# A change to a kernel

A Trainium2 kernel in raw Bass. Each change is traced through the code before it is run; then its result is given, and at the end why.

## The inputs

From the reference program:

~~~python
D_MODEL = 1024
BATCH = 1
SEQ = 512
DEPTH = 2
N_MIXERS = 2
N_A = (DEPTH + 1) // 2
N_B = DEPTH // 2
A_HEADS = 16
A_KV_HEADS = 4
A_GROUP = A_HEADS // A_KV_HEADS
A_HEAD_DIM = 64
A_QKV = A_HEADS * A_HEAD_DIM + 2 * A_KV_HEADS * A_HEAD_DIM
WINDOW = 128
BLK = 128
B_HEADS = 16
Q_LORA = 384
KV_LORA = 256
NOPE_DIM = 64
ROPE_DIM = 32
V_DIM = 64
B_IN = Q_LORA + KV_LORA + ROPE_DIM
ROPE_THETA = 10000.0
D_FF = int(math.ceil(8 * D_MODEL / 3 / 256) * 256)
EPS = 1e-6
NEG = -1e30
kernel_name = "hybrid_swa_sink_alibi_mla_swiglu_encoder"
_drawn_inputs = setup_inputs
def setup_inputs(seed: int = 0) -> dict:
    key = jax.random.key(seed)
    ks = jax.random.split(key, 20)
    def w(k, shape, fan_in):
        return jax.random.normal(k, shape, jnp.float32) * (fan_in ** -0.5)
    def gain(k, shape):
        return 1.0 + 0.02 * jax.random.normal(k, shape, jnp.float32)
    x = jax.random.normal(ks[0], (BATCH, SEQ, D_MODEL), jnp.float32)
    offset = jax.random.randint(ks[1], (BATCH, 1), 0, 1024, dtype=jnp.int32)
    positions = offset + jnp.arange(SEQ, dtype=jnp.int32)[None, :]
    return {
        "x": x,
        "positions": positions,
        "norm_mix": gain(ks[2], (DEPTH, D_MODEL)),
        "norm_ffn": gain(ks[3], (DEPTH, D_MODEL)),
        "a_w_qkv": w(ks[4], (N_A, D_MODEL, A_QKV), D_MODEL),
        "a_sink": 0.5 * jax.random.normal(ks[5], (N_A, A_HEADS), jnp.float32),
        "a_w_o": w(ks[6], (N_A, A_HEADS * A_HEAD_DIM, D_MODEL), A_HEADS * A_HEAD_DIM),
        "b_w_in": w(ks[7], (N_B, D_MODEL, B_IN), D_MODEL),
        "b_g_q": gain(ks[8], (N_B, Q_LORA)),
        "b_g_kv": gain(ks[9], (N_B, KV_LORA)),
        "b_w_uq": w(ks[10], (N_B, Q_LORA, B_HEADS * (NOPE_DIM + ROPE_DIM)), Q_LORA),
        "b_w_ukv": w(ks[11], (N_B, KV_LORA, B_HEADS * (NOPE_DIM + V_DIM)), KV_LORA),
        "b_w_o": w(ks[12], (N_B, B_HEADS * V_DIM, D_MODEL), B_HEADS * V_DIM),
        "ffn_w_gu": w(ks[13], (DEPTH, D_MODEL, 2 * D_FF), D_MODEL),
        "ffn_w_down": w(ks[14], (DEPTH, D_FF, D_MODEL), D_FF),
        "final_norm": gain(ks[15], (D_MODEL,)),
    }
def setup_inputs(seed=0):
    import zlib
    import numpy as np
    out = dict(_drawn_inputs(seed))
    spreads = {}
    factors = {'norm_mix': 5.948,
     'norm_ffn': 2.866,
     'a_sink': 5.193,
     'b_g_q': 8.0,
     'b_g_kv': 8.0,
     'final_norm': 2.86}
    for name, (base, spread) in spreads.items():
        noise = np.random.default_rng([zlib.crc32(name.encode()), seed]).standard_normal(out[name].shape)
        drawn = base * np.exp(spread * noise) if base else spread * noise
        out[name] = __import__('jax').numpy.asarray(drawn.astype(out[name].dtype))
    for name, factor in factors.items():
        out[name] = (out[name] * factor).astype(out[name].dtype)
    return out
~~~

## The kernel

This version passes the check below. Parts that the changes do not touch are left out, as marked.

~~~python
from contextlib import ExitStack
import numpy as np
import concourse.bass as bass
from concourse import mybir
F32 = mybir.dt.float32
F32R = mybir.dt.float32r
I32 = mybir.dt.int32
ALU = mybir.AluOpType
ACT = mybir.ActivationFunctionType
AX_X = mybir.AxisListType.X
P = 128
D = 1024
KD = D // P
T = 512
NT = T // P
HEADS = 16
GROUPS = 4
HG = HEADS // GROUPS
HD = 64
WINDOW = 128
QL, KVL, ROPE, NOPE = 384, 256, 32, 64
B_IN = QL + KVL + ROPE
QK = NOPE + ROPE
# ... lines 24 to 26 left out
EPS = 1e-6
# ... lines 28 to 30 left out
C_K, C_V, C_Q, C_WOA = 0, 2, 4, 12
C_FFN0 = C_WOA + KD
C_HALF = 2 * HALF + KD
# ... lines 34 to 38 left out
W_COLS = KD * P
W_DOWN = HALF * P
W_LAT = 2 * B_IN
W_UQ = QL // P * HG * QK
W_UKV = KVL // P * HG * 2 * HD
U_K, U_Q, U_WOA = 0, 2, 10
U_FFN0 = U_WOA + KD
U_B = U_FFN0 + 2 * C_HALF
U_BG = 8
U_WOB = U_B + U_BG * GROUPS
# ... lines 49 to 56 left out
T_FIN = T_B + B_TG * GROUPS - HG
O_NORM0, O_A = 0, 1
# ... lines 59 to 65 stand in the diff
ROUND = 12582912.0
TAB_STEPS = 21
def two_pi_parts():
    rest, parts = 2.0 * np.pi, []
    for _ in range(4):
        m, e = np.frexp(rest)
        part = float(np.ldexp(np.floor(m * 2048.0), int(e) - 11))
        parts.append(part)
        rest -= part
    return parts
def build(nc, x, positions, norm_mix, norm_ffn, a_w_qkv, a_sink, a_w_o, b_w_in, b_g_q, b_g_kv,
          b_w_uq, b_w_ukv, b_w_o, ffn_w_gu, ffn_w_down, final_norm, out):
    ctx = ExitStack()
    with ctx:
# ... lines 80 to 85 left out
        def tile(name, shape, dtype=F32):
            t, place["at"] = tile_at(name, shape, dtype, place["at"])
            return t
        def region(start, specs):
            tiles, at = [], start
            for name, shape, dtype in specs:
                t, at = tile_at(name, shape, dtype, at)
                tiles.append(t)
            return tiles
        h = tile("h", [P, KD, T])
        x_hi = tile("x_hi", [P, KD, T], F32R)
        x_lo = tile("x_lo", [P, KD, T], F32R)
# ... lines 98 to 101 left out
        scratch = place["at"]
# ... lines 103 to 105 left out
        w_lo = [tile(f"w_lo{s}", [P, SLOT], F32R) for s in range(2)]
        ident = tile("ident", [P, P])
# ... lines 108 to 113 stand in the diff
        eps = tile("eps", [P, 1])
        par_all = tile("par_all", [P, GROUPS, 2 * HG])
# ... lines 116 to 119 left out
        cos_n = tile("cos_n", [P, NT, ROPE])
        sin_n = tile("sin_n", [P, NT, ROPE])
        x_start = ot_start - 2 * 4 * KD * T
        x_n, sq0, ss0, ss0_hi, ss0_lo = region(ot_start, [
            ("x_n", [P, NT, D], F32), ("sq0", [P, 2, T], F32), ("ss0", [P, T], F32),
            ("ss0_hi", [P, T], F32R), ("ss0_lo", [P, T], F32R)])
        (q_tmp, aq_hi, aq_lo, k_dup, kp_hi, kp_lo, v_all, av_hi, av_lo, near, bias, s_a, apt_hi, apt_lo) = \
            region(scratch, [
                ("q_tmp", [P, T], F32), ("aq_hi", [P, 2, T], F32R), ("aq_lo", [P, 2, T], F32R),
                ("k_dup", [P, GROUPS, T], F32), ("kp_hi", [P, 2, T], F32R), ("kp_lo", [P, 2, T], F32R),
                ("v_all", [P, NT, GROUPS * HD], F32),
                ("av_hi", [P, NT, 3 * HD], F32R), ("av_lo", [P, NT, 3 * HD], F32R),
# ... lines 132 to 140 stand in the diff
            ("gate_t", [P, T], F32), ("gate_s", [P, T], F32), ("hid", [P, T], F32)])
        sq1, ss1, ss1_hi, ss1_lo, h_fin, g_fin = region(scratch + 24 * 1024, [
# ... lines 143 to 157 left out
        lat, lat_sq = region(scratch + 54 * 1024, [("lat", [P, NT, B_IN], F32), ("lat_sq", [P, QL], F32)])
        banks = [ctx.enter_context(nc.psum_tensor(f"bank{i}", [P, T], F32)) for i in range(8)]
# ... lines 160 to 166 stand in the diff
        w_ready = sem("w_ready")
        w_used = sem("w_used")
        pool_consts = sem("pool_consts")
        vec_consts = sem("vec_consts")
        near_p = sem("near_p")
        near_v = sem("near_v")
        tab_v = sem("tab_v")
        tab_a = sem("tab_a")
        proj_done = sem("proj_done")
        proj_free = sem("proj_free")
        pt_done = sem("pt_done")
        pt_hi_ready = sem("pt_hi_ready")
        pt_free = sem("pt_free")
# ... lines 180 to 183 left out
        o_free = sem("o_free")
        x_hi_ready = sem("x_hi_ready")
        x_ready = sem("x_ready")
        sq_ready = sem("sq_ready")
        ss_ready = sem("ss_ready")
# ... lines 189 to 197 stand in the diff
        kp_hi_ready = sem("kp_hi_ready")
        kp_ready = sem("kp_ready")
# ... lines 200 to 222 left out
        def wait(eng, s, value):
            eng.wait_ge(s, value)
            if not isinstance(value, int):
                eng.nop(nofuse=True)
        def f(ap):
            return ap.bitcast(F32)
        def raw_part(s, cols, kv):
            w = w_raw[s][:, 0:cols]
            return w if not kv else w.rearrange("p (b c d) -> p b c d", c=2, d=HD)
        def split_part(w, s, cols, kv):
# ... lines 233 to 252 stand in the diff
        gu_v = [ffn_w_gu[i].rearrange("(k p) (j n) -> p k j n", p=P, n=P) for i in range(2)]
        down_v = [ffn_w_down[i].rearrange("(k p) (m n) -> p k m n", p=P, n=P) for i in range(2)]
# ... lines 255 to 259 left out
        def _(sp):
            def load(c2, s, src, cols):
                if not (isinstance(c2, int) and c2 == 0):
                    wait(sp, w_ready, 2 * c2 + s - 1)
                dst = w_raw[s][:, 0:src.shape[1] * cols].rearrange("p (k n) -> p k n", n=cols)
                sp.dma_start(dst, src).then_inc(w_in[s], 16)
# ... lines 266 to 276 stand in the diff
            sp.dma_start(sink_in[:], a_sink[0].partition_broadcast(P)).then_inc(small_in, 16)
            sp.dma_start(pos_k[:], positions[0].partition_broadcast(P)).then_inc(small_in, 16)
# ... lines 279 to 287 left out
            def load_ffn(layer, c0):
                for half in range(2):
                    c2 = c0 // 2 + half * C_HALF // 2
# ... lines 291 to 293 left out
                    with sp.Fori(0, KD // 2) as i:
                        for s in range(2):
# ... lines 296 to 301 stand in the diff
            with sp.Fori(0, GROUPS) as g:
                load(C_B // 2 + g, 0, uq_v[:, :, g, :], HG * QK)
                load(C_B // 2 + g, 1, ukv_v[:, :, g, :], HG * 2 * HD)
            load_wo(1, C_WOB)
            sp.wait_ge(w_used, C_WOB + 1)
# ... lines 307 to 315 left out
        def _(pool):
            def w_split_hi(c2, s, cols, kv=False):
                wait(pool, w_in[s], 16 * c2 + 16)
                if not (isinstance(c2, int) and c2 == 0):
                    wait(pool, w_used, 2 * c2 + s - 1)
                pool.tensor_scalar(split_part(w_hi, s, cols, kv), raw_part(s, cols, kv), 1.0, 1.0, ALU.mult, ALU.mult) \
                    .then_inc(w_hi_ready, 1)
            def sum_squares(n, m, b, first=False):
                wait(pool, sq_ready, n.base + m + 1)
                if first:
                    if n.number:
                        pool.wait_ge(sslo_ready, n.number)
                    pool.tensor_scalar(n.ss[:], n.sq[:, b, :], 1.0, 1.0, ALU.mult, ALU.mult).then_inc(ss_ready, 1)
                else:
                    wait(pool, ss_ready, n.base + m)
                    pool.tensor_tensor(n.ss[:], n.ss[:], n.sq[:, b, :], ALU.add).then_inc(ss_ready, 1)
            pool.memset(ident[:], 0.0).then_inc(pool_consts, 1)
            pool.wait_ge(pool_consts, 1)
            pool.affine_select(out=ident[:], in_=ident[:], compare_op=ALU.not_equal, fill=1.0, base=0,
                               pattern=[[-1, P]], channel_multiplier=1).then_inc(pool_consts, 1)
# ... lines 336 to 356 stand in the diff
                view = near[:, qb, 0:nk * P]
                pool.wait_ge(near_v, 2 * qb + 2)
                pool.affine_select(out=view, in_=view, compare_op=ALU.is_ge, fill=MASKED, base=WINDOW - gap,
                                   pattern=[[-1, nk * P]], channel_multiplier=1).then_inc(near_p, 1)
# ... lines 361 to 367 stand in the diff
            pool.wait_ge(pool_consts, 2 + HEADS)
            pool.wait_ge(vec_consts, 7)
            def a_group(g):
# ... lines 371 to 373 left out
                wait(pool, pt_done, T_A + A_TG * g)
# ... lines 375 to 407 left out
            def ffn_half(layer, half, n, next_cols):
                c2 = ((C_FFN0, C_FFN1)[layer] + half * C_HALF) // 2
                j0 = (2 * layer + half) * HALF
                def hidden(j, cols):
                    w_split_hi(c2 + j + 1, 0, cols)
                    wait(pool, silu_ready, j0 + j + 1)
                    pool.tensor_tensor(gate_s[:], gate_s[:], rs_t[:], ALU.mult).then_inc(silu_rs_ready, 1)
                    w_split_hi(c2 + j + 1, 1, cols)
                with pool.Fori(0, HALF - 1) as j:
                    hidden(j, W_COLS)
                hidden(HALF - 1, W_DOWN)
                def pair(i, cols, first=False):
                    for s in range(2):
                        if cols:
                            w_split_hi(c2 + HALF + 1 + i, s, cols)
                        if n is not None:
                            sum_squares(n, 2 * i + s, s, first=first and s == 0)
                pair(0, W_DOWN, first=True)
                with pool.Fori(1, KD // 2 - 1) as i:
                    pair(i, W_DOWN)
# ... lines 428 to 433 stand in the diff
            w_split_hi(C_B // 2, 0, W_UQ)
            w_split_hi(C_B // 2, 1, W_UKV, kv=True)
# ... lines 436 to 457 left out
        def _(act):
            def split_x(n, m, b, src=None):
                src = h[:, m, :] if src is None else src
                wait(act, n.block_sem, n.block_base + m + 1)
# ... lines 462 to 464 left out
                if n.number or not isinstance(m, int):
                    wait(act, ss_ready, n.base + m - 1)
                act.activation(n.sq[:, b, :], src, ACT.Square).then_inc(sq_ready, 1)
# ... lines 468 to 486 stand in the diff
            for t in range(NT):
                act.activation(v_all[:, t, :], banks[t][:, 0:GROUPS * HD], ACT.Copy, scale=rs_n[:, 2 * t:2 * t + 1]) \
# ... lines 489 to 500 left out
            def a_q_hi(g, i, first=False):
                if not first:
                    wait(act, s_done, 16 * g)
                wait(act, proj_free, U_Q + 2 * g + i + 1)
                act.activation(aq_hi[:, i, :], q_tmp[:], ACT.Copy).then_inc(q_hi_ready, 1)
            act.wait_ge(k_dup_ready, 6)
            act.wait_ge(proj_free, U_Q)
            a_k_hi(0, first=True)
            a_q_hi(0, 0, first=True)
# ... lines 510 to 518 stand in the diff
                    if u == 0:
# ... lines 520 to 567 left out
            def ffn_half(layer, half, n):
                u0 = (U_FFN0, U_FFN1)[layer] + half * C_HALF
                j0 = (2 * layer + half) * HALF
                with act.Fori(0, HALF) as j:
                    wait(act, proj_free, u0 + 2 * j + 1)
                    act.activation(gate_s[:], gate_t[:], ACT.Silu).then_inc(silu_ready, 1)
                    wait(act, proj_free, u0 + 2 * j + 2)
                    act.activation(f_hi[:, j, :], hid[:], ACT.Copy).then_inc(f_hi_ready, 1)
                if n is not None:
                    with act.Fori(0, KD // 2) as i:
                        for s in range(2):
                            split_x(n, 2 * i + s, s, h_fin[:, s, :] if n.gain is None else None)
# ... lines 580 to 587 stand in the diff
            act.wait_ge(lat_ready, 2 * NT)
# ... lines 589 to 595 left out
            for i, width in enumerate((QL, KVL)):
                act.activation(lat_stat[:, 1, i * NT:(i + 1) * NT], lat_stat[:, 0, i * NT:(i + 1) * NT], ACT.Sqrt,
                               scale=1.0 / width, bias=eps[:, 0:1]).then_inc(lrms_ready, 1)
# ... lines 599 to 688 left out
            b_group(GROUPS - 1, True)
# ... lines 690 to 696 stand in the diff
                    .then_inc(out_ready[1], 1)
        @block.tensor
        def _(pe):
            def product(o, lh, ll, rh, rl, start, stop):
                pe.matmul(o, ll, rh, start=start, stop=False)
                pe.matmul(o, lh, rl, start=False, stop=False)
                return pe.matmul(o, lh, rh, start=False, stop=stop)
            def w_block(s, cols, k):
                return w_hi[s][:, k * cols:(k + 1) * cols], w_lo[s][:, k * cols:(k + 1) * cols]
            def project(c2, s, unit, unit_base, src_hi, src_lo, blocks=KD, ready=None):
                pe.wait_ge(w_ready, 2 * c2 + s + 1)
                if not (isinstance(unit_base, int) and unit + unit_base < 2):
                    pe.wait_ge(proj_free, unit_base + unit - 1)
                for k in range(blocks):
                    if ready is not None:
                        pe.wait_ge(*ready(k))
                    wh, wl = w_block(s, P, k)
                    last = product(banks[6 + unit % 2][:], wh, wl, src_hi[:, k, :], src_lo[:, k, :],
                                   k == 0, k == blocks - 1)
# ... lines 716 to 733 stand in the diff
                for t in range(NT):
                    if m == 0:
# ... lines 736 to 747 stand in the diff
                    for k in range(4):
                        wh, wl = w_block(s, GROUPS * HD, k)
                        xk = (4 * s + k, slice(t * P, (t + 1) * P))
# ... lines 751 to 756 stand in the diff
            a_q(0, 1)
# ... lines 758 to 817 left out
            def wo_phase(c0, u0, o_count):
                pe.wait_ge(o_free, o_count)
# ... lines 820 to 822 left out
            def ffn_half(layer, half, n, fin=None):
                c2 = ((C_FFN0, C_FFN1)[layer] + half * C_HALF) // 2
# ... lines 825 to 835 stand in the diff
                def down(i, s, first=False):
                    project(c2 + HALF + i, s, s, u0 + 2 * HALF + 2 * i, f_hi, f_lo, blocks=HALF,
                            ready=(lambda k: (f_ready, j0 + k + 1)) if first else None)
                def turn(m0, s):
                    pe.wait_ge(proj_free, U_DOWN1 + m0 + s + 1)
                    pe.wait_ge(pt_free, T_FIN + m0 + s - 1)
# ... lines 842 to 862 left out
            for c in range(4):
                pe.wait_ge(w_ready, C_LAT + c + 1)
                for t in range(NT):
                    for kk in range(2):
# ... lines 867 to 869 left out
                        wh, wl = w_block(c % 2, B_IN, kk)
# ... lines 871 to 1002 left out
        def _(dve):
            def w_split_lo(c2, s, cols, kv=False):
                wait(dve, w_hi_ready, 2 * c2 + s + 1)
                dve.tensor_tensor(split_part(w_lo, s, cols, kv), raw_part(s, cols, kv), f(split_part(w_hi, s, cols, kv)),
                                  ALU.subtract) \
                    .then_inc(w_ready, 1)
            def split_x_lo(n, m):
                wait(dve, x_hi_ready, n.base + m + 1)
                dve.scalar_tensor_tensor(x_lo[:, m, :], h[:, m, :], gains[:, n.gain, m, :], f(x_hi[:, m, :]),
                                         ALU.mult, ALU.subtract).then_inc(x_ready, 1)
# ... lines 1013 to 1041 stand in the diff
                view = near[:, qb, 0:nk * P]
# ... lines 1043 to 1072 stand in the diff
                    rows = slice(a * HD, (a + 1) * HD)
                    for b in range(2):
                        ins = dve.tensor_tensor(k_dup[b * HD:(b + 1) * HD, 2 * m + a, :], banks[6 + m][rows, :],
                                                rs_t[rows, :], ALU.mult)
                        if a == 1 and b == 1:
# ... lines 1078 to 1087 stand in the diff
                    wait(dve, kp_hi_ready, 2 * g + b + 1)
                    dve.tensor_tensor(kp_lo[rows, b, :], k_dup[rows, g, :], f(kp_hi[rows, b, :]), ALU.subtract) \
# ... lines 1090 to 1095 left out
            def a_q_out(g, i, first=False):
# ... lines 1097 to 1099 left out
                dve.scalar_tensor_tensor(q_tmp[:], banks[6 + i][:], HD ** -0.5, rs_t[:], ALU.mult, ALU.mult) \
                    .then_inc(proj_free, 1)
            def a_q_lo(g, i):
                wait(dve, q_hi_ready, 2 * g + i + 1)
                dve.tensor_tensor(aq_lo[:, i, :], q_tmp[:], f(aq_hi[:, i, :]), ALU.subtract).then_inc(q_ready, 1)
            a_k_lo(0)
            for i in range(2):
# ... lines 1107 to 1118 stand in the diff
                wait(dve, exp_ready, count)
                dve.reciprocal(stat[:, 2, u % 8:u % 8 + 1], stat[:, 1, u % 8:u % 8 + 1]).then_inc(rsum_ready, 1)
# ... lines 1121 to 1187 left out
            def add_to_h(c, bank_s, m, used, dst=None):
                wait(dve, w_used, used)
                dst = h[:, m, :] if dst is None else dst
                dve.tensor_tensor(dst, h[:, m, :], banks[6 + bank_s][:], ALU.add).then_inc(proj_free, 1)
            def wo_phase(n, c0):
                with dve.Fori(0, KD // 2) as i:
                    for s in range(2):
                        w_split_lo(c0 // 2 + 1 + i, s, W_COLS)
# ... lines 1196 to 1208 stand in the diff
                    dve.tensor_tensor(gate_t[:], banks[6][:], rs_t[:], ALU.mult).then_inc(proj_free, 1)
                    w_split_lo(c2 + j + 1, 1, cols)
                    wait(dve, w_used, 2 * c2 + 2 * j + 2)
                    wait(dve, silu_rs_ready, j0 + j + 1)
                    if not (isinstance(j, int) and j0 + j == 0):
                        wait(dve, f_ready, j0 + j)
# ... lines 1215 to 1224 stand in the diff
                                      g_fin[:, m, :].unsqueeze(1).to_broadcast([P, NT, P]), ALU.mult) \
                        .then_inc(pt_free, 1)
# ... lines 1227 to 1244 left out
                pair(KD // 2 - 1, next_cols)
                if n is not None:
# ... lines 1247 to 1260 stand in the diff
            w_split_lo(C_B // 2, 0, W_UQ)
            w_split_lo(C_B // 2, 1, W_UKV, kv=True)
            def rotate(view, cos_v, sin_v, a, b, base):
                dve.tensor_tensor(a, view, cos_v, ALU.mult).then_inc(rope_v, 1)
                dve.tensor_tensor(b[..., 0:16], view[..., 16:32], sin_v[..., 0:16], ALU.mult).then_inc(rope_v, 1)
                dve.tensor_tensor(b[..., 16:32], view[..., 0:16], sin_v[..., 16:32], ALU.mult).then_inc(rope_v, 1)
                wait(dve, rope_v, base + 3)
# ... lines 1268 to 1296 left out
            for hd in range(HG):
# ... lines 1298 to 1301 left out
                ins = dve.tensor_tensor(bk_lo[NOPE:QK, hd, :], rope_a[NOPE:QK, :], f(bk_hi[NOPE:QK, hd, :]), ALU.subtract)
# ... lines 1303 to 1388 left out
            with dve.Fori(0, GROUPS - 1) as g:
# ... lines 1390 to 1399 stand in the diff
                    .then_inc(out_ready[0], 1)
# ... lines 1401 to 1415 left out
~~~

## The check

Each version is built for the chip and then run in the instruction-level simulator with its race detector on. The run must end, and the outputs must be finite and agree with the reference within bounds. A version can fail by a data race, a semaphore race, a deadlock, NaN or inf, wrong values, a read of memory that it has not written, or a refusal by the build. The simulator fills memory that was never written with NaN and refuses most reads of bytes that still belong to an earlier tile.

## Change 1, to the kernel above

~~~diff
--- before.py
+++ after.py
@@ -59,7 +59,6 @@
 O_NORM1 = O_A + 4 * GROUPS
 O_B = O_NORM1 + 1
 O_NORM3 = O_B + 2 * GROUPS
-O_NORM4 = O_NORM3 + 1
 S_A = 16
 S_B = S_A + 16 * GROUPS
 INV_FREQ = np.float32(10000.0) ** (-np.arange(16, dtype=np.float32) * np.float32(2.0) / np.float32(32))
@@ -108,6 +107,7 @@
         ones = tile("ones", [P, P], F32R)
         rs_t = tile("rs_t", [P, T])
         rs_n = tile("rs_n", [P, 8])
+        ms_n = tile("ms_n", [P, 3, 8])
         gains = tile("gains", [P, 4, KD, 1])
         g_q = tile("g_q", [P, QL // P])
         g_kv = tile("g_kv", [P, KVL // P])
@@ -132,9 +132,10 @@
                 ("near", [P, NT, 3 * P], F32), ("bias", [P, 2, 3 * P], F32),
                 ("s_a", [P, 2, HG, SA], F32),
                 ("apt_hi", [P, 2, 3, T], F32R), ("apt_lo", [P, 2, 3, T], F32R)])
-        pos_k, pos_q, dist_i, pos_f, inv_f, ang, turns, turns_hi, half_sin = region(scratch + 58 * 1024, [
-            ("pos_k", [P, T], I32), ("pos_q", [P, NT], I32), ("dist_i", [P, NT, 3 * P], I32),
-            ("pos_f", [P, NT], F32), ("inv_f", [P, 16], F32), ("ang", [P, NT, 16], F32),
+        pos_k, pos_q, dist_i = region(scratch + 58 * 1024, [
+            ("pos_k", [P, T], I32), ("pos_q", [P, NT], I32), ("dist_i", [P, NT, 3 * P], I32)])
+        pos_r, pos_f, inv_f, ang, turns, turns_hi, half_sin = region(scratch, [
+            ("pos_r", [P, NT], I32), ("pos_f", [P, NT], F32), ("inv_f", [P, 16], F32), ("ang", [P, NT, 16], F32),
             ("turns", [P, NT, 16], F32), ("turns_hi", [P, NT, 16], F32), ("half_sin", [P, NT, 16], F32)])
         f_hi, f_lo, gate_t, gate_s, hid = region(ot_start, [
             ("f_hi", [P, HALF, T], F32R), ("f_lo", [P, HALF, T], F32R),
@@ -160,7 +161,9 @@
         def sem(name):
             return ctx.enter_context(nc.semaphore(name))
         x_in = [sem(f"x_in{i}") for i in range(NT)]
+        gain_in = sem("gain_in")
         small_in = sem("small_in")
+        pos_in = sem("pos_in")
         gfin_in = sem("gfin_in")
         w_in = [sem(f"w_in{i}") for i in range(2)]
         w_hi_ready = sem("w_hi_ready")
@@ -189,9 +192,11 @@
         sshi_ready = sem("sshi_ready")
         sslo_ready = sem("sslo_ready")
         st_done = sem("st_done")
-        rs_t_ready = sem("rs_t_ready")
+        ms_ready = sem("ms_ready")
         rms_n = sem("rms_n")
+        rs_step = sem("rs_step")
         rs_n_ready = sem("rs_n_ready")
+        rs_spread = sem("rs_spread")
         k_dup_ready = sem("k_dup_ready")
         q_hi_ready = sem("q_hi_ready")
         q_ready = sem("q_ready")
@@ -233,20 +238,20 @@
             w = w[s][:, 0:cols]
             return w if not kv else w.rearrange("p (c b d) -> p b c d", c=2, d=HD)
         class Norm:
-            def __init__(self, number, gain, block_sem, block_base, tiles, sum_t, sum_n, o_index):
+            def __init__(self, number, gain, block_sem, block_base, tiles, sums, o_index):
                 self.number, self.gain, self.base = number, gain, KD * number
                 self.block_sem, self.block_base = block_sem, block_base
                 self.sq, self.ss, self.ss_hi, self.ss_lo = tiles
-                self.sum_t, self.sum_n, self.o_index = sum_t, sum_n, o_index
+                self.sums, self.o_index = sums, o_index
         later = (sq1, ss1, ss1_hi, ss1_lo)
         U_DOWN0 = U_FFN0 + C_HALF + 2 * HALF
         U_DOWN1 = U_FFN1 + C_HALF + 2 * HALF
         norms = [
-            Norm(0, 0, pt_free, 0, (sq0, ss0, ss0_hi, ss0_lo), banks[5], banks[4][:, 0:8], O_NORM0),
-            Norm(1, 2, proj_free, U_WOA, later, banks[5], None, O_NORM1),
-            Norm(2, 1, proj_free, U_DOWN0, later, None, banks[7][:, B_IN - QL:B_IN - QL + 8], None),
-            Norm(3, 3, proj_free, U_WOB, later, banks[5], None, O_NORM3),
-            Norm(4, None, proj_free, U_DOWN1, later, None, banks[5][:, 0:8], O_NORM4)]
+            Norm(0, 0, pt_free, 0, (sq0, ss0, ss0_hi, ss0_lo), banks[4][:, 0:8], O_NORM0),
+            Norm(1, 2, proj_free, U_WOA, later, banks[4][:, 0:8], O_NORM1),
+            Norm(2, 1, proj_free, U_DOWN0, later, banks[7][:, B_IN - QL:B_IN - QL + 8], None),
+            Norm(3, 3, proj_free, U_WOB, later, banks[4][:, 0:8], O_NORM3),
+            Norm(4, None, proj_free, U_DOWN1, later, banks[5][:, 0:8], None)]
         qkv_v = a_w_qkv[0].rearrange("(k p) (j n) -> p k j n", p=P, n=P)
         v_v = a_w_qkv[0].rearrange("(k p) n -> p k n", p=P)
         wo_v = [w[0].rearrange("(k p) (m n) -> p k m n", p=P, n=P) for w in (a_w_o, b_w_o)]
@@ -266,11 +271,15 @@
             xv = x[0].rearrange("(t p) d -> p t d", p=P)
             for t in range(NT):
                 sp.dma_start(x_n[:, t, :], xv[:, t, :]).then_inc(x_in[t], 16)
+            def load_gain(i, g, landed):
+                with nc.allow_non_contiguous_dma(reason="gains by partition"):
+                    sp.dma_start(gains[:, i, :, 0], g.rearrange("(k p) -> p k", p=P)).then_inc(landed, 16)
+            load_gain(0, norm_mix[0], gain_in)
+            load(0, 0, qkv_v[:, :, 8, :], P)
+            load(0, 1, qkv_v[:, :, 9, :], P)
+            for i, g in enumerate((norm_mix[1], norm_ffn[0], norm_ffn[1])):
+                load_gain(i + 1, g, small_in)
             with nc.allow_non_contiguous_dma(reason="gains by partition"):
-                for i, g in enumerate((norm_mix[0], norm_mix[1], norm_ffn[0], norm_ffn[1])):
-                    sp.dma_start(gains[:, i, :, 0], g.rearrange("(k p) -> p k", p=P)).then_inc(small_in, 16)
-                load(0, 0, qkv_v[:, :, 8, :], P)
-                load(0, 1, qkv_v[:, :, 9, :], P)
                 sp.dma_start(g_q[:], b_g_q[0].rearrange("(k p) -> p k", p=P)).then_inc(small_in, 16)
                 sp.dma_start(g_kv[:], b_g_kv[0].rearrange("(k p) -> p k", p=P)).then_inc(small_in, 16)
                 sp.dma_start(pos_q[:], positions[0].rearrange("(t p) -> p t", p=P)).then_inc(small_in, 16)
@@ -296,6 +305,9 @@
                             load(c2 + HALF + i, s,
                                  down_v[layer][:, half * HALF:(half + 1) * HALF, 2 * i + s, :], P)
             load_wo(0, C_WOA)
+            sp.wait_ge(w_used, C_WOA + 1)
+            with nc.allow_non_contiguous_dma(reason="positions by partition"):
+                sp.dma_start(pos_r[:], positions[0].rearrange("(t p) -> p t", p=P)).then_inc(pos_in, 16)
             load_ffn(0, C_FFN0)
             for i in range(4):
                 load(C_LAT // 2 + i // 2, i % 2, in_v[:, 2 * i:2 * i + 2, :], B_IN)
@@ -336,21 +348,20 @@
             for i in range(HEADS):
                 slope = float(np.float32(2.0 ** (-8.0 * (i + 1) / HEADS)))
                 pool.memset(par_all[:, i // HG, i % HG:i % HG + 1], slope).then_inc(pool_consts, 1)
-            for i in range(ROPE // 2):
-                pool.memset(inv_f[:, i:i + 1], float(INV_FREQ[i])).then_inc(pool_consts, 1)
             w_split_hi(0, 0, W_COLS)
+            sum_squares(norms[0], 0, 0, first=True)
             w_split_hi(0, 1, W_COLS)
-            sum_squares(norms[0], 0, 0, first=True)
             sum_squares(norms[0], 1, 1)
             with pool.Fori(1, KD // 2) as i:
                 for s in range(2):
                     sum_squares(norms[0], 2 * i + s, s)
-            pool.wait_ge(small_in, 9 * 16)
+            pool.wait_ge(small_in, 8 * 16)
             for qb in range(NT):
                 k0, nk = A_KB[qb]
                 pool.tensor_tensor(dist_i[:, qb, 0:nk * P], pos_k[:, k0 * P:(k0 + nk) * P],
                                    pos_q[:, qb:qb + 1].to_broadcast([P, nk * P]), ALU.subtract).then_inc(near_p, 1)
-            w_split_hi(C_V // 2, 0, 4 * GROUPS * HD)
+            for s in range(2):
+                w_split_hi(C_V // 2, s, 4 * GROUPS * HD)
             for qb in range(NT):
                 k0, nk = A_KB[qb]
                 gap = (k0 - qb) * P
@@ -361,7 +372,6 @@
                 pool.wait_ge(near_p, NT + 2 * qb + 1)
                 pool.affine_select(out=view, in_=view, compare_op=ALU.is_ge, fill=MASKED, base=WINDOW + gap,
                                    pattern=[[1, nk * P]], channel_multiplier=-1).then_inc(near_p, 1)
-            w_split_hi(C_V // 2, 1, 4 * GROUPS * HD)
             for s in range(2):
                 w_split_hi(C_Q // 2, s, W_COLS)
             pool.wait_ge(near_p, 3 * NT)
@@ -428,6 +438,9 @@
                 pair(KD // 2 - 1, next_cols)
             wo_phase(norms[1], C_WOA)
             ffn_half(0, 0, None, W_COLS)
+            pool.wait_ge(pos_in, 16)
+            for i in range(ROPE // 2):
+                pool.memset(inv_f[:, i:i + 1], float(INV_FREQ[i])).then_inc(pool_consts, 1)
             ffn_half(0, 1, norms[2], W_LAT)
             w_split_hi(C_LAT // 2 + 1, 0, W_LAT)
             w_split_hi(C_LAT // 2 + 1, 1, W_LAT)
@@ -468,19 +481,14 @@
             def rms(n):
                 act.wait_ge(ss_ready, n.base + KD)
                 act.activation(n.ss_hi[:], n.ss[:], ACT.Copy).then_inc(sshi_ready, 1)
-                act.wait_ge(st_done, n.number + 1)
-                if n.sum_n is not None:
-                    act.activation(rs_n[:], n.sum_n, ACT.Sqrt, scale=1.0 / D, bias=eps[:, 0:1]).then_inc(rms_n, 1)
-                if n.sum_t is not None:
-                    act.activation(rs_t[:], n.sum_t[:], ACT.Sqrt, scale=1.0 / D, bias=eps[:, 0:1]) \
-                        .then_inc(o_free, 1)
-            act.wait_ge(small_in, 9 * 16)
+                act.wait_ge(ms_ready, n.number + 1)
+                act.activation(ms_n[:, 1, :], ms_n[:, 0, :], ACT.Sqrt).then_inc(rms_n, 1)
+            act.wait_ge(gain_in, 16)
             for s in range(2):
                 split_x(norms[0], s, s)
             with act.Fori(1, KD // 2) as i:
                 for s in range(2):
                     split_x(norms[0], 2 * i + s, s)
-            act.wait_ge(vec_consts, 1)
             rms(norms[0])
             act.wait_ge(w_used, C_V + 2)
             act.wait_ge(rs_n_ready, 1)
@@ -510,9 +518,6 @@
             a_q_hi(0, 1, first=True)
             act.wait_ge(s_free, S_A)
             a_v_hi(0, first=True)
-            act.wait_ge(tab_v, TAB_STEPS)
-            act.activation(half_sin[:], ang[:], ACT.Sin, scale=0.5).then_inc(tab_a, 1)
-            act.activation(sin_n[:, :, 16:32], ang[:], ACT.Sin).then_inc(tab_a, 1)
             def a_group(g, last):
                 def expo(u):
                     n, hd = u // HG, u % HG
@@ -580,8 +585,11 @@
                     rms(n)
             wo_phase(norms[1])
             ffn_half(0, 0, None)
+            act.wait_ge(tab_v, TAB_STEPS)
+            act.activation(half_sin[:], ang[:], ACT.Sin, scale=0.5).then_inc(tab_a, 1)
+            act.activation(sin_n[:, :, 16:32], ang[:], ACT.Sin).then_inc(tab_a, 1)
             ffn_half(0, 1, norms[2])
-            act.wait_ge(rs_n_ready, 2)
+            act.wait_ge(rs_n_ready, 3)
             for t in range(NT):
                 act.activation(lat[:, t, 0:QL], banks[2 * t][:, 0:QL], ACT.Copy, scale=rs_n[:, 2 * t:2 * t + 1]) \
                     .then_inc(lat_ready, 1)
@@ -690,7 +698,7 @@
             wo_phase(norms[3])
             ffn_half(1, 0, None)
             ffn_half(1, 1, norms[4])
-            act.wait_ge(rs_n_ready, 3)
+            act.wait_ge(rs_n_ready, 5)
             act.wait_ge(pt_free, T_FIN + KD)
             for t in (1, 3):
                 act.activation(out_n[:, t, :], out_n[:, t, :], ACT.Copy, scale=rs_n[:, 2 * t:2 * t + 1]) \
@@ -716,18 +724,29 @@
                 last.then_inc(w_used, 1)
             def sum_partitions(n):
                 pe.wait_ge(sslo_ready, n.number + 1)
+                for t in range(NT):
+                    o = n.sums[:, 2 * t:2 * t + 2]
+                    pe.matmul(o, n.ss_lo[:, t * P:(t + 1) * P], ones[:, 0:2], start=True, stop=False)
+                    last = pe.matmul(o, n.ss_hi[:, t * P:(t + 1) * P], ones[:, 0:2], start=False, stop=True)
+                last.then_inc(st_done, 1)
+            def spread(n):
+                pe.wait_ge(rs_n_ready, n.number + 1)
                 if n.o_index:
                     pe.wait_ge(o_free, n.o_index)
-                if n.sum_t is not None:
-                    pe.matmul(n.sum_t[:], ones[:], n.ss_lo[:], start=True, stop=False)
-                    last = pe.matmul(n.sum_t[:], ones[:], n.ss_hi[:], start=False, stop=True)
-                if n.sum_n is not None:
-                    for t in range(NT):
-                        o = n.sum_n[:, 2 * t:2 * t + 2]
-                        pe.matmul(o, n.ss_lo[:, t * P:(t + 1) * P], ones[:, 0:2], start=True, stop=False)
-                        last = pe.matmul(o, n.ss_hi[:, t * P:(t + 1) * P], ones[:, 0:2], start=False, stop=True)
-                last.then_inc(st_done, 1)
+                for t in range(NT):
+                    last = pe.transpose(banks[5][:, t * P:(t + 1) * P],
+                                        rs_n[:, 2 * t:2 * t + 1].to_broadcast([P, P]), ident[:])
+                last.then_inc(rs_spread, 1)
             pe.wait_ge(pool_consts, 2)
+            def k_block(k):
+                for s in range(2):
+                    if k == 0:
+                        pe.wait_ge(w_ready, s + 1)
+                    pe.wait_ge(x_ready, k + 1)
+                    wh, wl = w_block(s, P, k)
+                    last = product(banks[6 + s][:], wh, wl, x_hi[:, k, :], x_lo[:, k, :], k == 0, k == KD - 1)
+                    if k == KD - 1:
+                        last.then_inc(w_used, 1)
             for m in range(KD):
                 if m >= 2:
                     pe.wait_ge(pt_free, m - 1)
@@ -736,12 +755,12 @@
                         pe.wait_ge(x_in[t], 16)
                     last = pe.transpose(banks[3 + m % 2][:, t * P:(t + 1) * P], x_n[:, t, m * P:(m + 1) * P], ident[:])
                 last.then_inc(pt_done, 1)
-            pe.wait_ge(vec_consts, 7)
-            project(0, 0, 0, 0, x_hi, x_lo, ready=lambda k: (x_ready, k + 1))
+                if m >= 2:
+                    k_block(m - 2)
+            k_block(KD - 2)
+            k_block(KD - 1)
+            pe.wait_ge(vec_consts, 6)
             pe.wait_ge(pt_free, KD)
-            sum_partitions(norms[0])
-            project(0, 1, 1, 0, x_hi, x_lo)
-            pe.wait_ge(rms_n, 1)
             for s in range(2):
                 pe.wait_ge(w_ready, C_V + s + 1)
                 for t in range(NT):
@@ -751,6 +770,9 @@
                         last = product(banks[t][:, 0:GROUPS * HD], x_hi[:, xk[0], xk[1]], x_lo[:, xk[0], xk[1]],
                                        wh, wl, s == 0 and k == 0, s == 1 and k == 3)
                 last.then_inc(w_used, 1)
+                if s == 0:
+                    sum_partitions(norms[0])
+            spread(norms[0])
             def a_q(g, i):
                 project(C_Q // 2 + g, i, i, U_Q + 2 * g, x_hi, x_lo)
             a_q(0, 0)
@@ -825,11 +847,25 @@
                 u0 = (U_FFN0, U_FFN1)[layer] + half * C_HALF
                 j0 = (2 * layer + half) * HALF
                 if n is not None:
-                    project(c2, 0, 0, u0, x_hi, x_lo, ready=lambda k: (x_ready, n.base + k + 1))
+                    def part(s, blocks):
+                        if blocks[0] == 0:
+                            pe.wait_ge(w_ready, 2 * c2 + s + 1)
+                            pe.wait_ge(proj_free, u0 + s - 1)
+                        for k in blocks:
+                            pe.wait_ge(x_ready, n.base + k + 1)
+                            wh, wl = w_block(s, P, k)
+                            last = product(banks[6 + s][:], wh, wl, x_hi[:, k, :], x_lo[:, k, :],
+                                           k == 0, k == KD - 1)
+                        return last
+                    part(0, range(KD - 1))
                     sum_partitions(n)
+                    part(1, range(KD - 3))
+                    spread(n)
+                    part(0, [KD - 1]).then_inc(w_used, 1)
+                    part(1, [KD - 3, KD - 2, KD - 1]).then_inc(w_used, 1)
                 else:
                     project(c2, 0, 0, u0, x_hi, x_lo)
-                project(c2, 1, 1, u0, x_hi, x_lo)
+                    project(c2, 1, 1, u0, x_hi, x_lo)
                 with pe.Fori(1, HALF) as j:
                     for s in range(2):
                         project(c2 + j, s, s, u0 + 2 * j, x_hi, x_lo)
@@ -1013,29 +1049,46 @@
             def split_sum(n):
                 dve.wait_ge(sshi_ready, n.number + 1)
                 dve.tensor_tensor(n.ss_lo[:], n.ss[:], f(n.ss_hi[:]), ALU.subtract).then_inc(sslo_ready, 1)
-            def invert_t(n, count):
+            steps = [0]
+            def rs_stepped(ins):
+                steps[0] += 1
+                ins.then_inc(rs_step, 1)
+                dve.wait_ge(rs_step, steps[0])
+            def invert_n(n):
+                dve.wait_ge(st_done, n.number + 1)
+                dve.tensor_scalar(ms_n[:, 0, :], n.sums, 1.0 / D, EPS, ALU.mult, ALU.add).then_inc(ms_ready, 1)
+                dve.wait_ge(rms_n, n.number + 1)
+                rs_stepped(dve.reciprocal(rs_n[:], ms_n[:, 1, :]))
+                rs_stepped(dve.tensor_tensor(ms_n[:, 2, :], ms_n[:, 0, :], rs_n[:], ALU.mult))
+                rs_stepped(dve.scalar_tensor_tensor(ms_n[:, 2, :], ms_n[:, 2, :], -0.5, rs_n[:], ALU.mult, ALU.mult))
+                dve.scalar_tensor_tensor(rs_n[:], ms_n[:, 2, :], 1.5, rs_n[:], ALU.add, ALU.mult) \
+                    .then_inc(rs_n_ready, 1)
+            def take_rs_t(n):
+                dve.wait_ge(rs_spread, {0: 1, 1: 2, 3: 3}[n.number])
+                dve.tensor_copy(rs_t[:], banks[5][:]).then_inc(o_free, 1)
                 dve.wait_ge(o_free, n.o_index + 1)
-                dve.reciprocal(rs_t[:], rs_t[:]).then_inc(rs_t_ready, 1)
-                dve.wait_ge(rs_t_ready, count)
-            def invert_n(count):
-                dve.wait_ge(rms_n, count)
-                dve.reciprocal(rs_n[:], rs_n[:]).then_inc(rs_n_ready, 1)
             dve.memset(eps[:], EPS).then_inc(vec_consts, 1)
             dve.memset(f(ones[:]), 1.0).then_inc(vec_consts, 1)
             for t in (kp_hi, kp_lo, av_hi, av_lo):
                 dve.memset(f(t[:]), 0.0).then_inc(vec_consts, 1)
-            w_split_lo(0, 0, W_COLS)
-            w_split_lo(0, 1, W_COLS)
-            dve.wait_ge(small_in, 9 * 16)
-            with dve.Fori(0, KD // 2) as i:
-                for s in range(2):
-                    m = 2 * i + s
-                    wait(dve, pt_done, m + 1)
-                    dve.tensor_copy(h[:, m, :], banks[3 + s][:]).then_inc(pt_free, 1)
-                    split_x_lo(norms[0], m)
+            def read_x(m):
+                dve.wait_ge(pt_done, m + 1)
+                dve.tensor_copy(h[:, m, :], banks[3 + m % 2][:]).then_inc(pt_free, 1)
+            read_x(0)
+            dve.wait_ge(gain_in, 16)
+            for m in range(KD):
+                if m + 1 < KD:
+                    read_x(m + 1)
+                split_x_lo(norms[0], m)
+                if m < 2:
+                    w_split_lo(0, m, W_COLS)
             split_sum(norms[0])
+            w_split_lo(C_V // 2, 0, 4 * GROUPS * HD)
+            dve.wait_ge(small_in, 8 * 16)
             dve.tensor_scalar(par_all[:, :, HG:], sink_in[:].rearrange("p (g h) -> p g h", g=GROUPS), -1.0, None,
                               ALU.mult).then_inc(vec_consts, 1)
+            w_split_lo(C_V // 2, 1, 4 * GROUPS * HD)
+            invert_n(norms[0])
             for qb in range(NT):
                 nk = A_KB[qb][1]
                 dve.wait_ge(near_p, qb + 1)
@@ -1043,30 +1096,7 @@
                 dve.tensor_copy(view, dist_i[:, qb, 0:nk * P]).then_inc(near_v, 1)
                 dve.wait_ge(near_v, 2 * qb + 1)
                 dve.scalar_tensor_tensor(view, view, -1.0, view, ALU.mult, ALU.min).then_inc(near_v, 1)
-            tab = [0]
-            def step(ins):
-                tab[0] += 1
-                ins.then_inc(tab_v, 1)
-                dve.wait_ge(tab_v, tab[0])
-            dve.wait_ge(pool_consts, 2 + HEADS + ROPE // 2)
-            step(dve.tensor_copy(pos_f[:], pos_q[:]))
-            for t in range(NT):
-                step(dve.tensor_scalar(ang[:, t, :], inv_f[:], pos_f[:, t:t + 1], None, ALU.mult))
-            step(dve.tensor_scalar(turns[:], ang[:], float(1.0 / (2.0 * np.pi)), None, ALU.mult))
-            step(dve.tensor_scalar(turns[:], turns[:], ROUND, None, ALU.add))
-            step(dve.tensor_scalar(turns[:], turns[:], ROUND, None, ALU.subtract))
-            step(dve.tensor_scalar(turns_hi[:], turns[:], 1.0 / 2048.0, None, ALU.mult))
-            step(dve.tensor_scalar(turns_hi[:], turns_hi[:], ROUND, None, ALU.add))
-            step(dve.tensor_scalar(turns_hi[:], turns_hi[:], ROUND, 2048.0, ALU.subtract, ALU.mult))
-            step(dve.tensor_tensor(turns[:], turns[:], turns_hi[:], ALU.subtract))
-            for part in two_pi_parts():
-                step(dve.scalar_tensor_tensor(ang[:], turns_hi[:], -part, ang[:], ALU.mult, ALU.add))
-                step(dve.scalar_tensor_tensor(ang[:], turns[:], -part, ang[:], ALU.mult, ALU.add))
-            step(dve.tensor_scalar(ang[:], ang[:], 3.1415925, -3.1415925, ALU.min, ALU.max))
-            assert tab[0] == TAB_STEPS
-            w_split_lo(C_V // 2, 0, 4 * GROUPS * HD)
-            invert_n(1)
-            invert_t(norms[0], 1)
+            take_rs_t(norms[0])
             for m in range(2):
                 dve.wait_ge(w_used, m + 1)
                 for a in range(2):
@@ -1078,10 +1108,7 @@
                             ins.then_inc(proj_free, 1)
                         else:
                             ins.then_inc(k_dup_ready, 1)
-                if m == 0:
-                    w_split_lo(C_V // 2, 1, 4 * GROUPS * HD)
-            for s in range(2):
-                w_split_lo(C_Q // 2, s, W_COLS)
+                w_split_lo(C_Q // 2, m, W_COLS)
             def a_k_lo(g):
                 for b in range(2):
                     rows = slice(b * HD, (b + 1) * HD)
@@ -1107,12 +1134,6 @@
                 a_q_out(0, i, first=True)
                 a_q_lo(0, i)
             a_v_lo(0)
-            dve.wait_ge(tab_a, 1)
-            step(dve.tensor_tensor(turns[:], half_sin[:], half_sin[:], ALU.mult))
-            step(dve.tensor_scalar(cos_n[:, :, 0:16], turns[:], -2.0, 1.0, ALU.mult, ALU.add))
-            step(dve.tensor_scalar(cos_n[:, :, 16:32], turns[:], -2.0, 1.0, ALU.mult, ALU.add))
-            dve.wait_ge(tab_a, 2)
-            step(dve.tensor_scalar(sin_n[:, :, 0:16], sin_n[:, :, 16:32], -1.0, None, ALU.mult))
             ot_lo_q = ot_lo[:].rearrange("p (g a) (n q) -> p g a n q", a=2, n=NT)
             ot_hi_q = ot_hi[:].rearrange("p (g a) (n q) -> p g a n q", a=2, n=NT)
             def invert_sum(count, u):
@@ -1196,13 +1217,11 @@
                         add_to_h(c0, s, 2 * i + s, c0 + 2 * i + s + 1)
                         split_x_lo(n, 2 * i + s)
                 split_sum(n)
-            def ffn_half(layer, half, n, rs_count, next_cols):
+            def ffn_half(layer, half, n, next_cols, mid=None):
                 c2 = ((C_FFN0, C_FFN1)[layer] + half * C_HALF) // 2
                 j0 = (2 * layer + half) * HALF
                 def hidden(j, cols, ahead=True):
                     w_split_lo(c2 + j + 1, 0, cols)
-                    if rs_count is not None and isinstance(j, int) and j == 0:
-                        invert_t(norms[2 * layer + 1], rs_count)
                     wait(dve, w_used, 2 * c2 + 2 * j + 1)
                     if not (isinstance(j, int) and j0 + j == 0):
                         wait(dve, silu_ready, j0 + j)
@@ -1215,10 +1234,15 @@
                     dve.tensor_tensor(hid[:], banks[7][:], gate_s[:], ALU.mult).then_inc(proj_free, 1)
                     wait(dve, f_hi_ready, j0 + j + 1)
                     dve.tensor_tensor(f_lo[:, j, :], hid[:], f(f_hi[:, j, :]), ALU.subtract).then_inc(f_ready, 1)
+                if half == 0:
+                    invert_n(norms[2 * layer + 1])
+                    take_rs_t(norms[2 * layer + 1])
                 hidden(0, W_COLS)
                 with dve.Fori(1, HALF - 1) as j:
                     hidden(j, W_COLS)
                 hidden(HALF - 1, W_DOWN)
+                if mid is not None:
+                    mid()
                 def turned(m, s):
                     wait(dve, pt_done, T_FIN + m + 1)
                     dve.tensor_tensor(out_n_v[:, :, m, :], banks[3 + s][:].rearrange("p (t n) -> p t n", t=NT),
@@ -1247,14 +1271,44 @@
                     split_sum(n)
                 if final:
                     turned(KD - 1, 1)
+            tab = [0]
+            def step(ins):
+                tab[0] += 1
+                ins.then_inc(tab_v, 1)
+                dve.wait_ge(tab_v, tab[0])
+            def angles():
+                dve.wait_ge(pool_consts, 2 + HEADS + ROPE // 2)
+                step(dve.tensor_copy(pos_f[:], pos_r[:]))
+                for t in range(NT):
+                    step(dve.tensor_scalar(ang[:, t, :], inv_f[:], pos_f[:, t:t + 1], None, ALU.mult))
+                step(dve.tensor_scalar(turns[:], ang[:], float(1.0 / (2.0 * np.pi)), None, ALU.mult))
+                step(dve.tensor_scalar(turns[:], turns[:], ROUND, None, ALU.add))
+                step(dve.tensor_scalar(turns[:], turns[:], ROUND, None, ALU.subtract))
+                step(dve.tensor_scalar(turns_hi[:], turns[:], 1.0 / 2048.0, None, ALU.mult))
+                step(dve.tensor_scalar(turns_hi[:], turns_hi[:], ROUND, None, ALU.add))
+                step(dve.tensor_scalar(turns_hi[:], turns_hi[:], ROUND, 2048.0, ALU.subtract, ALU.mult))
+                step(dve.tensor_tensor(turns[:], turns[:], turns_hi[:], ALU.subtract))
+                for part in two_pi_parts():
+                    step(dve.scalar_tensor_tensor(ang[:], turns_hi[:], -part, ang[:], ALU.mult, ALU.add))
+                    step(dve.scalar_tensor_tensor(ang[:], turns[:], -part, ang[:], ALU.mult, ALU.add))
+                step(dve.tensor_scalar(ang[:], ang[:], 3.1415925, -3.1415925, ALU.min, ALU.max))
+                assert tab[0] == TAB_STEPS
+            def cosines():
+                dve.wait_ge(tab_a, 1)
+                step(dve.tensor_tensor(turns[:], half_sin[:], half_sin[:], ALU.mult))
+                step(dve.tensor_scalar(cos_n[:, :, 0:16], turns[:], -2.0, 1.0, ALU.mult, ALU.add))
+                step(dve.tensor_scalar(cos_n[:, :, 16:32], turns[:], -2.0, 1.0, ALU.mult, ALU.add))
+                dve.wait_ge(tab_a, 2)
+                step(dve.tensor_scalar(sin_n[:, :, 0:16], sin_n[:, :, 16:32], -1.0, None, ALU.mult))
             out_n_v = out_n[:].rearrange("p t (m n) -> p t m n", n=P)
             wo_phase(norms[1], C_WOA)
-            ffn_half(0, 0, None, 2, W_COLS)
-            ffn_half(0, 1, norms[2], None, W_LAT)
+            ffn_half(0, 0, None, W_COLS)
+            angles()
+            ffn_half(0, 1, norms[2], W_LAT, mid=cosines)
             w_split_lo(C_LAT // 2 + 1, 0, W_LAT)
             w_split_lo(C_LAT // 2 + 1, 1, W_LAT)
-            invert_n(2)
-            dve.wait_ge(rs_n_ready, 2)
+            invert_n(norms[2])
+            dve.wait_ge(rs_n_ready, 3)
             for t in range(NT):
                 dve.tensor_scalar(lat[:, t, QL:B_IN], banks[2 * t + 1][:, 0:B_IN - QL], rs_n[:, 2 * t:2 * t + 1], None,
                                   ALU.mult).then_inc(lat_ready, 1)
@@ -1390,10 +1444,10 @@
                 b_group(g, False, W_UQ, W_UKV)
             b_group(GROUPS - 1, True, W_COLS, W_COLS)
             wo_phase(norms[3], C_WOB)
-            ffn_half(1, 0, None, 3, W_COLS)
-            ffn_half(1, 1, norms[4], None, 0)
-            invert_n(3)
-            dve.wait_ge(rs_n_ready, 3)
+            ffn_half(1, 0, None, W_COLS)
+            ffn_half(1, 1, norms[4], 0)
+            invert_n(norms[4])
+            dve.wait_ge(rs_n_ready, 5)
             dve.wait_ge(pt_free, T_FIN + KD)
             for t in (0, 2):
                 dve.tensor_scalar(out_n[:, t, :], out_n[:, t, :], rs_n[:, 2 * t:2 * t + 1], None, ALU.mult) \
~~~

### Trace

1. Hunks in order, no judgement.
- O_NORM4 goes. `ms_n` [P,3,8] is added.
- The rotary tables leave `scratch + 58 * 1024` for `region(scratch, ...)`, with a new `pos_r`. `pos_k, pos_q, dist_i` stay.
- New semaphores: `gain_in`, `pos_in`, `ms_ready`, `rs_step`, `rs_spread`. `rs_t_ready` goes.
- Norm gets one `sums` slice: bank 4 for norms 0, 1, 3; bank 7 for 2; bank 5 for 4.
- SP: gain 0 counts on `gain_in`; a `pos_r` DMA follows load_wo(0).
- Pool: the `inv_f` memsets move between the FFN halves; the V slot 1 split moves earlier.
- ACT: rms takes the root of `ms_n`; the two Sin calls move between FFN halves.
- PE: `k_block` interleaved with transposes; `spread` through bank 5; FFN split into `part`.
- DVE: `invert_n` with a Newton step, `take_rs_t`, `read_x`, `angles`, `cosines`.

2. Counts. `small_in` now gets three gains, g_q, g_kv, pos_q, sink and pos_k: 8 DMAs, and both waits ask `8 * 16`. `vec_consts` gets 6 memsets and then par_all; PE waits 6, Pool waits 7. `rs_n_ready` rises once per norm, so norm 2 gives 3 and norm 4 gives 5, as the waits ask. `rs_spread` map {0:1, 1:2, 3:3} matches three spreads. These agree.

3. Does the prologue lock up? PE transposes m=0, 1, then m=2 after `pt_free` 1, then runs k_block(0), which needs `w_ready` 1 and 2 and `x_ready` 1. DVE: read_x(0), read_x(1), split 0, w_lo 0, read_x(2) (pt_done 3, already given before k_block(0)), split 1, w_lo 1. Pool gives `w_hi` 1, squares 0, `w_hi` 2. At m=4, PE waits `pt_free` 3, which DVE gives in read_x(2). At the end k_block(6) and (7) need `x_ready` 8, which DVE reaches with no further PE help. No cycle.

4. V and norm 0. Pool splits slot 0 after `w_used >= 1` and slot 1 after 2, both given by k_block(7). sum_partitions runs after V s=0 and writes bank 4, after `pt_free, KD`. DVE has split both V slots before invert_n, ACT answers `ms_ready`, and spread waits `rs_n_ready`. The near loop follows on DVE while Pool waits `near_v`; no loop closes. spread reads `rs_n` broadcast as the data operand with `ident` ready since `pool_consts` 2. Each Newton operation is followed by a `rs_step` wait, so no same-engine read is stale; the last product's readers wait `rs_n_ready`.

5. FFN on PE: part(0, 0..6), sums, part(1, 0..4), spread, then block 7 and blocks 5..7. Banks 6 and 7 each keep one group open, with sums in bank 4 and the transpose in bank 5. DVE does invert_n and take_rs_t ahead of hidden(0), and both weight slots were split in wo_phase. No cycle here.

6. Where do the moved tables lie? `region(scratch, ...)` starts with `pos_r` 16 B, `pos_f` 16, `inv_f` 64, then `ang`, `turns`, `turns_hi`, `half_sin` at 256 each: about 1.1 KiB from `scratch`. The other user to compare is `f_hi, f_lo, gate_t, gate_s, hid = region(ot_start, ...)`. D_FF is 2816, 22 blocks, so HALF = 11. `f_hi` is 11*2048 = 22528 B; `f_lo` spans 22528 to 45056; the region ends at 51200.

7. How far is `scratch` from `ot_start`? The defining lines are left out. The rearranges of `ot_hi` and `ot_lo` fit [P, 8, 512], 16384 B each, and x_n..ss0_lo (26 KiB) also sit there, which suggests 32768. Could it be 51200 or more, clearing the FFN region? Sum in bytes: h 16384, x_hi and x_lo 32768, gap 51200; attention scratch 2048+8192+8192+8192+4096+6144+6144+3072 = 46080, `s_a` at least 12288 if a row holds 3 blocks, `apt` 24576, total 82944; six weight slots of at least 1408*4 = 33792. That is 217088, above about 208 KiB, which the Trainium skill gives as usable on trn2. The passing version fits, so the gap is smaller. With at least 4 KiB of small tiles it is under 45056. So `scratch` falls inside `f_lo`; at 32768 it is exactly `f_lo[:, 5, :]`, bytes 32768 to 34816.

8. Life of `pos_r`. SP waits `w_used, C_WOA + 1` = 13, then starts the DMA with `.then_inc(pos_in, 16)`. Its only wait is Pool's `pool.wait_ge(pos_in, 16)`, after Pool's whole ffn_half(0, 0). Meanwhile DVE in ffn_half(0, 0) at j=5 runs `dve.tensor_tensor(f_lo[:, j, :], ...)` into the same bytes. DVE's waits there are `w_hi_ready`, `w_used`, `silu_*`, `f_ready` and `f_hi_ready`; none follows `pos_in`. Weight DMAs issued later by SP count on `w_in`, and the skill's DMA page says two DMAs are not ordered by their queue. So no wait on `pos_in` orders the DMA write and DVE's write.

9. Even with the DMA landed early, hidden(5) overwrites `pos_r` with a low part, and `step(dve.tensor_copy(pos_f[:], pos_r[:]))` in `angles` reads that as integers.

10. Second half. `half_sin` is written by ACT before its ffn_half(0, 1), and `mid()` reads it after hidden(10), past another overwrite by hidden(5). `cosines` then writes `turns`, again inside `f_lo[:, 5, :]`, while PE's first down project may be reading `f_lo`: PE waits `w_ready`, `proj_free` and `f_ready`, all given before `mid`. An unordered pair.

11. Are Pool's `inv_f` memsets against PE's down reads also loose? Pool's last split with s=1 waits `w_used` 2*(c2+HALF+4)+0, which is 2*c2+30, all 30 units of the half. That pair is ordered.

12. Weighing: the semaphore counts hold and no deadlock appears. The table move puts live data under `f_lo`. First met is likely the `pos_r` DMA against DVE's `f_lo` write at j=5; the wrong rotary tables would come later. The gap is inferred from the space sum, which is the remaining doubt. The forecast is a data race.

Verdict before the run: it fails with a data race (chance of passing: 12 in 100).

### Result

The version read memory that it had not written, or went out of bounds.

~~~text
RuntimeError: Attempt to read data for sbuf tensor pos_r_98 (id: 55) accessed memory that's potentially conflicting with
  - f_lo_106 (line 84, 
~~~

## Trying a fix

Steps 6 to 9 found it: the cut message's `pos_r_98` read meets `f_lo_106`. All seven tables need bytes outside both the FFN region and `sq1`. At a likely gap of 32768, `scratch + 22 * 1024` gives that, in `kp_lo`, dead once `w_used` reaches 13; step 10's tables move too.

~~~diff
--- before.py
+++ after.py
@@ -135,5 +135,5 @@
         pos_k, pos_q, dist_i = region(scratch + 58 * 1024, [
             ("pos_k", [P, T], I32), ("pos_q", [P, NT], I32), ("dist_i", [P, NT, 3 * P], I32)])
-        pos_r, pos_f, inv_f, ang, turns, turns_hi, half_sin = region(scratch, [
+        pos_r, pos_f, inv_f, ang, turns, turns_hi, half_sin = region(scratch + 22 * 1024, [
             ("pos_r", [P, NT], I32), ("pos_f", [P, NT], F32), ("inv_f", [P, 16], F32), ("ang", [P, NT, 16], F32),
             ("turns", [P, NT, 16], F32), ("turns_hi", [P, NT, 16], F32), ("half_sin", [P, NT, 16], F32)])
~~~

With the likely gap of 32768, the FFN tiles end at `scratch` + 18432. The tables take 1152 bytes from 22528, below `sq1` at 24576. PE's last `kp_lo` reads precede the `w_used` count that SP waits for, so the DMA is ordered, and the later table writes follow `pos_in`. No count or space total changes. The risk is a left-out tile in that gap, or a later fault that the refused read hid. Chance of passing: 79 in 100.

The patched version passed the check.

The run confirms that the moved tables clear the overlap and that the new start breaks no other checked order; the patched version was not run on a chip. The patch cures the fault and gives up nothing of the change. That `scratch` lies 32768 bytes above `ot_start` remains a guess at left-out lines. By the same arithmetic, any aligned start from `scratch + 18432` to `scratch + 23424` clears both printed neighbours.

## Why change 1 failed

The rule comes from the check's text: most reads of bytes that still belong to an earlier tile are refused. Before the change the tables sat beyond 58 KiB above `scratch`, and the prologue finished with them, taking its positions from `pos_q`, before attention or the FFN wrote there. A chip would be harmed too: with the DMA landed, the code makes DVE overwrite the positions before reading them, giving wrong rotary tables (not run).

The trace in hindsight. The cause was reached, but step 12 chose the wrong failure. Step 9 already held the reported event, and step 12 filed it as "the wrong rotary tables would come later", as though the read would go through and yield only bad values. The DVE program order from `ffn_half(0, 0, None, W_COLS)` to `angles()` makes that read certain to follow the overwrite.

Step 8 found no chain between the DMA and the FFN write. Step 12 assumed the detector would report that pair before the read; the run reported the read. Whether the detector would object to that pair is not shown.

The sums of step 7 hold on recount. The second overlap, of step 10, is absent from the patched version, because the same move takes `half_sin` and `turns` out too.

To carry over. When tables move to a hand-placed address, compare their byte range with every region used between their write and last read; if another tile's write is sure to come before the read, and nothing makes the table's own write come after it, expect a refused read. Where the two writes also have no order between them, they form a race as well.
